# A change to a kernel

A Trainium2 kernel in Tile for eight cores. Each change is traced through the code before it is run; then its result is given, and at the end why.

## The inputs

From the reference program:

~~~python
D_MODEL = 1024
BATCH = 1
SEQ = 512
DEPTH = 1
CHUNK = 128
SGU_HEADS = 8
SGU_HEAD_DIM = D_MODEL // SGU_HEADS
SGU_WIDTH = SGU_HEADS * SGU_HEAD_DIM
POOL_WINDOWS = (2, 4, 8, 16)
POOL_GROUPS = len(POOL_WINDOWS)
POOL_WIDTH = D_MODEL
POOL_GROUP_DIM = POOL_WIDTH // POOL_GROUPS
N_BRANCHES = 2
SPLIT_SGU = 2 * SGU_WIDTH
SPLIT_POOL = SPLIT_SGU + POOL_WIDTH
IN_WIDTH = SPLIT_POOL + N_BRANCHES * D_MODEL
N_EXPERTS = 16
N_EXPERT_GROUPS = 4
EXPERTS_PER_GROUP = N_EXPERTS // N_EXPERT_GROUPS
TOP_K = 2
D_EXPERT = D_MODEL // 2
N_MOD = 6
EPS = 1e-6
kernel_name = 'hybrid_sgu_pool_grouped_moe_adaln'
_drawn_inputs = setup_float32
def setup_float32(seed: int = 0) -> dict:
    key = jax.random.key(0)
    ks = jax.random.split(key, 24)
    f32 = jnp.float32
    nrm = lambda k, shape, s: jax.random.normal(k, shape, f32) * s
    L, D = DEPTH, D_MODEL
    return {
        'x': nrm(ks[0], (BATCH, SEQ, D), 1.0),
        'c': nrm(ks[1], (BATCH, D), 1.0),
        'w_ada': nrm(ks[2], (L, D, N_MOD * D), 0.5 * D ** -0.5),
        'b_ada': nrm(ks[3], (L, N_MOD * D), 0.02),
        'norm_mix_g': 1.0 + nrm(ks[4], (L, D), 0.02),
        'w_in': nrm(ks[5], (L, D, IN_WIDTH), D ** -0.5),
        'v_norm_g': 1.0 + nrm(ks[6], (L, SGU_WIDTH), 0.02),
        'sgu_w': nrm(ks[7], (L, SGU_HEADS, CHUNK, CHUNK), CHUNK ** -0.5),
        'sgu_b': 1.0 + nrm(ks[8], (L, SGU_HEADS, CHUNK), 0.1),
        'pool_w': nrm(ks[9], (L, POOL_GROUPS, POOL_GROUP_DIM, POOL_GROUP_DIM), POOL_GROUP_DIM ** -0.5),
        'pool_scale': 1.0 + nrm(ks[10], (L, POOL_WIDTH), 0.1),
        'w_branch_a': nrm(ks[11], (L, SGU_WIDTH, D), SGU_WIDTH ** -0.5),
        'w_branch_b': nrm(ks[12], (L, POOL_WIDTH, D), POOL_WIDTH ** -0.5),
        'w_out': nrm(ks[13], (L, D, D), D ** -0.5),
        'norm_ffn_g': 1.0 + nrm(ks[14], (L, D), 0.02),
        'router_w': nrm(ks[15], (D, N_EXPERTS), D ** -0.5),
        'router_bias': nrm(ks[16], (N_EXPERTS,), 0.01),
        'w_exp_gate': nrm(ks[17], (L, N_EXPERTS, D, D_EXPERT), D ** -0.5),
        'w_exp_up': nrm(ks[18], (L, N_EXPERTS, D, D_EXPERT), D ** -0.5),
        'w_exp_down': nrm(ks[19], (L, N_EXPERTS, D_EXPERT, D), D_EXPERT ** -0.5),
        'final_norm_g': 1.0 + nrm(ks[20], (D,), 0.02),
    }
def setup_float32(seed=0):
    import zlib
    import numpy as np
    out = dict(_drawn_inputs(seed))
    spreads = {}
    factors = {'norm_mix_g': 6.159,
     'v_norm_g': 17.753,
     'final_norm_g': 8.116,
     'norm_ffn_g': 8.0,
     'router_bias': 4.248}
    for name, (base, spread) in spreads.items():
        noise = np.random.default_rng([zlib.crc32(name.encode()), seed]).standard_normal(out[name].shape)
        drawn = base * np.exp(spread * noise) if base else spread * noise
        out[name] = jnp.asarray(drawn.astype(out[name].dtype))
    for name, factor in factors.items():
        out[name] = (out[name] * factor).astype(out[name].dtype)
    return out
def setup_inputs():
    return {k: jnp.asarray(v).astype(jnp.bfloat16) for k, v in setup_float32(0).items()}
~~~

## The kernel

This version passes the check below. Parts that the changes do not touch are left out, as marked.

~~~python
import numpy as np
import ml_dtypes
from contextlib import ExitStack
import concourse.bass as bass
from concourse import mybir
AF = mybir.ActivationFunctionType
OP = mybir.AluOpType
AX = mybir.AxisListType
BF = mybir.dt.bfloat16
F32 = mybir.dt.float32
# ... lines 11 to 16 stand in the diff
NS = 4 * C
def input_shard_spec():
    return {
        "c": (None, ALL),
        "w_ada": (None, ALL, None),
        "norm_ffn_g": (None, ALL),
        "v_norm_g": (None, ALL),
        "sgu_w": (None, ALL, None, None),
        "sgu_b": (None, ALL, None),
        "pool_w": (None, QUAD, None, "hbm"),
        "pool_scale": (None, ALL),
        "w_branch_a": (None, None, ALL),
        "w_branch_b": (None, None, ALL),
        "w_out": (None, None, ALL),
        "router_w": (ALL, None),
        "w_exp_gate": (None, QUAD, None, "hbm"),
        "w_exp_up": (None, QUAD, None, "hbm"),
        "w_exp_down": (None, QUAD, "hbm", None),
        "final_norm_g": (ALL,),
    }
def _const_tables():
    bf = ml_dtypes.bfloat16
    i = np.arange(128)
    ident = np.eye(128, dtype=np.float32)
    causal_t = (i[:, None] <= i[None, :]).astype(np.float32)
    before = (i[:, None] < i[None, :]).astype(np.float32)
    ones = np.ones((128, 128), np.float32)
    mats = np.concatenate([ident, causal_t, before, ones], axis=1).astype(bf)
    band = np.zeros((4, 128, 4, 128), np.float32)
    for g, w in enumerate((2, 4, 8, 16)):
        d = i[None, :] - i[:, None]
        inside = ((d >= 0) & (d < w)).astype(np.float32)
        first = inside / np.minimum(i + 1, w)[None, :].astype(np.float32) - ident
        hi = first.astype(bf).astype(np.float32)
        band[g, :, 0] = hi
        band[g, :, 1] = first - hi
        band[g, :, 2] = inside / w - ident
        dp = d + 128
        band[g, :, 3] = ((dp >= 0) & (dp < w)).astype(np.float32) / w
    band = band.reshape(4 * 128, 512).astype(bf)
    iota = np.broadcast_to(np.arange(1, NS + 1), (128, NS)).astype(np.float16)
    tie = np.tile([4, 3, 2, 1], 4)
    low = (np.arange(4)[None, :] < np.arange(4)[:, None]).astype(np.float32).reshape(-1)
    small = np.concatenate([tie, low, np.tile(C * np.arange(4) + 1, 4)]).astype(np.float32)
# ... lines 61 to 76 stand in the diff
    pm = es.enter_context(tc.psum_pool(name="pm", bufs=5))
    pt = es.enter_context(tc.psum_pool(name="pt", bufs=2))
    psm = es.enter_context(tc.psum_pool(name="psm", bufs=1))
    def mm_tile(shape=(128, 512), name="mm", dtype=F32):
# ... lines 81 to 99 stand in the diff
    w_v, w_p, w_u, w_ga, w_gb = (
        win_tile(nm, n) for nm, n in (("w_v", 128), ("w_p", 256), ("w_u", 128), ("w_ga", 128), ("w_gb", 128))
    )
    hh8 = sb.tile([128, 8, 512], BF, name="hh8", tag="hh8")
# ... lines 104 to 166 stand in the diff
    r_st = sb.tile([128, 8, 24], F32, name="r_st")
    r_yb = sb.tile([128, 8, 1024], BF, name="r_yb")
    r_ya = sb.tile([128, 8, 1024], BF, name="r_ya")
    r_mg = [sb.tile([128, 8, 512], BF, name=f"r_mg{i}") for i in range(2)]
    r_rt = sb.tile([128, 8, 84], F32, name="r_rt")
    r_x = sb.tile([128, 8, C], BF, name="r_x")
    r_y = sb.tile([128, 8, C], BF, name="r_y")
    r_o = [sb.tile([128, 8, 130], F32, name=f"r_o{i}") for i in range(2)]
    shared = [r_mod, r_m2, r_st, r_yb, r_ya, *r_mg, r_rt, r_x, r_y, *r_o]
    class Exchange:
        def __init__(self, cc, tiles):
            self.cc, self.sem = cc, {id(t): s for t, s in zip(tiles, cc.sems)}
# ... lines 179 to 183 left out
        def gather(self, dst, src):
            self.run(dst, src, repeat="R p f -> S p R f")
        def gather_pj(self, dst, src):
            self.run(dst, src, repeat="R (q j) f -> S (R q) (j f)", sizes={"j": 8})
        def alltoall(self, dst, src):
            self.run(dst, src, rearrange="R p (S d) -> S p R d")
        def alltoall_pj(self, dst, src):
            self.run(dst, src, rearrange="R (q j) (S f) -> S (R q) (j f)", sizes={"j": 8, "S": 8})
    main = es.enter_context(
        tc.collective(replica_groups=GROUP, shared_outs=[t[:] for t in shared], sems=len(shared))
    )
    ex = Exchange(main, shared)
    mhalf = sb.tile([128, 4], F32, name="mhalf")
    G.memset(mhalf[:], -0.5)
    ones32 = sb.tile([128, 128], F32, name="ones32")
    G.memset(ones32[:], 1.0)
    def rsqrt(dst, src, n):
# ... lines 201 to 206 stand in the diff
    V.scalar_tensor_tensor(cact[:], cth[:], 1.0, cT[:], OP.add, OP.mult)
    cact2 = sb.tile([128, 2], F16, name="cact2")
    V.tensor_scalar(cact2[:, 0:1], cact[:], 0.5, None, OP.mult)
    V.scalar_tensor_tensor(cact2[:, 1:2], cact[:], 0.5, cact2[:, 0:1], OP.mult, OP.subtract)
    ps_md = sm_tile([128, 16, 2], "ps_md")
    for m in range(2):
        w = wada[:, m * 1024 : (m + 1) * 1024].rearrange("p (q j) -> p j q", j=8)
# ... lines 214 to 221 stand in the diff
    for ch in range(4):
        if ch % 2 == 0:
            S.activation(junk[:], x[:, ch, :], AF.Square, accum_out=ssx[:, ch : ch + 1])
        else:
            V.scalar_tensor_tensor(
                junk2[:], x[:, ch, :], 1.0, x[:, ch, :], OP.mult, OP.mult, accum_out=ssx[:, ch : ch + 1]
            )
    msx = sb.tile([128, 4], F32, name="msx")
# ... lines 230 to 235 stand in the diff
    amix = sb.tile([128, 8], F32, name="amix")
    V.scalar_tensor_tensor(amix[:], mod1[:, 8:16], 1.0, gmix[:], OP.add, OP.mult)
# ... lines 238 to 251 stand in the diff
            T.matmul(
# ... lines 253 to 298 stand in the diff
            for k in range(8):
                for i, h in enumerate((hh, hl)):
                    T.matmul(
                        o, h[k][:, ch * 128 : (ch + 1) * 128], w_p[:, k, :],
                        start=(k == 0 and i == 0), stop=(k == 7 and i == 1),
                    )
            S.activation(pTh[:, ch, :], o, AF.Copy, scale=rstdx[:, ch : ch + 1])
            V.scalar_tensor_tensor(pTl[:, ch, :], o, rstdx[:, ch : ch + 1], pTh[:, ch, :], OP.mult, OP.subtract)
    def chan_major(w):
        ps = mm_tile()
        for k in range(8):
# ... lines 310 to 316 stand in the diff
        n = slice(a * 128, (a + 1) * 128)
        for ch in range(4):
            o = ps[:, ch * 128 : (ch + 1) * 128]
            if ch == 0:
                seq = [(pTh[:, 0, n], 0), (pTl[:, 0, n], 0), (pTh[:, 0, n], 1)]
            else:
                seq = [(t[:, ch - d, n], 2 + d) for d in range(2) for t in (pTh, pTl)]
            for i, (l, b) in enumerate(seq):
                T.matmul(o, l, band[:, b, :], start=(i == 0), stop=(i == len(seq) - 1))
        qh = sb.tile([128, 512], BF, name=f"qh{a}")
        S.activation(qh[:], ps[:], AF.Copy)
# ... lines 328 to 403 stand in the diff
    shf, gf = mod[:, 1:2], mod[:, 3:4]
    gmh = sb.tile([128, 1], F32, name="gmh")
    V.tensor_scalar(gmh[:], mod[:, 0:1], 0.5, None, OP.mult)
    gp = sb.tile([128, 1], F32, name="gp")
    V.scalar_tensor_tensor(gp[:], mod[:, 2:3], 1.0, gffn, OP.add, OP.mult)
    rw32 = sb.tile([128, 2, 16], F32, name="rw32")
    V.tensor_copy(rw32[:, 0, :], rw[:])
# ... lines 411 to 452 stand in the diff
        for k in range(8):
            for i in range(2):
                r = r_mg[hf][:, k, i * 256 : (i + 1) * 256]
                T.matmul(ps_o[:], wo[:, k, :], lo16(r) if i else r, start=(k == 0 and i == 0), stop=(k == 7 and i == 1))
        V.scalar_tensor_tensor(x1[:, c], ps_o[:], gmh[:], xT[:, c], OP.mult, OP.add)
        S.activation(sq[:, c], x1[:, c], AF.Square)
    ps_r = sm_tile([128, 84], "ps_r")
    T.matmul(ps_r[:, 68:84], shb[:], rw32[:, 0, :], start=True, stop=True)
    for ch in range(4):
        c = slice(ch * 128, (ch + 1) * 128)
        T.matmul(ps_r[:, ch * 17 : ch * 17 + 16], x1[:, c], rw32[:, 1, :], start=True, stop=True)
        T.matmul(ps_r[:, ch * 17 + 16 : ch * 17 + 17], sq[:, c], ones32[:, 0:1], start=True, stop=True)
# ... lines 465 to 471 stand in the diff
        T.matmul(ps_x2[:, c], x1[:, c], ident32[:], start=(ch == 0), stop=(ch == 3), skip_group_check=True)
    R = sb.tile([128, 84], F32, name="R")
    V.tensor_reduce(R[:], r_rt[:].rearrange("p r f -> p f r"), axis=AX.X, op=OP.add)
    Rc = R[:, 0:68].rearrange("p (c e) -> p c e", c=4)
    def t4(name, n=4, dt=F32):
        return sb.tile([128, 4, n], dt, name=name)
    ms2 = sb.tile([128, 4], F32, name="ms2")
    V.tensor_scalar(ms2[:], Rc[:, :, 16], 1.0 / 1024, EPS, OP.mult, OP.add)
    rstd2 = sb.tile([128, 4], F32, name="rstd2")
    rsqrt(rstd2[:], ms2[:], 4)
    lg = t4("lg", 16)
    V.tensor_tensor(lg[:], Rc[:, :, 0:16], rstd2[:].unsqueeze(2).to_broadcast([128, 4, 16]), OP.mult)
    V.tensor_tensor(lg[:], lg[:], R[:, 68:84].unsqueeze(1).to_broadcast([128, 4, 16]), OP.add)
    mx = sb.tile([128, 4], F32, name="mx")
    V.tensor_reduce(mx[:], lg[:], axis=AX.X, op=OP.max)
    V.tensor_tensor(lg[:], lg[:], mx[:].unsqueeze(2).to_broadcast([128, 4, 16]), OP.subtract)
    ez = t4("ez", 16)
    S.activation(ez[:], lg[:], AF.Exp)
    sm = sb.tile([128, 4], F32, name="sm_")
    V.tensor_reduce(sm[:], ez[:], axis=AX.X, op=OP.add)
    V.reciprocal(sm[:], sm[:])
    pr = t4("pr", 16)
    V.tensor_tensor(pr[:], ez[:], sm[:].unsqueeze(2).to_broadcast([128, 4, 16]), OP.mult)
    sel = t4("sel", 16)
    V.tensor_tensor(sel[:], pr[:], rbias[:].unsqueeze(1).to_broadcast([128, 4, 16]), OP.add)
# ... lines 497 to 509 left out
    V.tensor_tensor(score[:], t1[:], t2[:], OP.add)
    score4 = score[:].rearrange("p (c g) -> p c g", c=4)
    gm = sb.tile([128, 4], F32, name="gm")
    V.tensor_reduce(gm[:], score4, axis=AX.X, op=OP.max)
    eq = t4("eq")
    V.tensor_tensor(eq[:], score4, gm[:].unsqueeze(2).to_broadcast([128, 4, 4]), OP.is_equal)
    V.tensor_tensor(eq[:], eq[:], c_tie.rearrange("p (c g) -> p c g", c=4), OP.mult)
    V.tensor_reduce(gm[:], eq[:], axis=AX.X, op=OP.max)
    M = t4("M")
    V.tensor_tensor(M[:], eq[:], gm[:].unsqueeze(2).to_broadcast([128, 4, 4]), OP.is_equal)
# ... lines 520 to 523 left out
    V.memset(Mp[:, 0, :], 0.0)
    for ch in range(3):
        V.tensor_tensor(Mp[:, ch + 1, :], Mp[:, ch, :], Mb[:, ch * 4 : ch * 4 + 4], OP.add)
    ps_k = sm_tile([128, 16], "ps_k")
    T.matmul(ps_k[:], before, Mb[:], start=True, stop=False)
    T.matmul(ps_k[:], ones, Mp[:].rearrange("p c g -> p (c g)"), start=False, stop=True)
    Q = sb.tile([128, 16], F32, name="Q")
    Mv = sb.tile([128, 16], F32, name="Mv")
    V.scalar_tensor_tensor(Mv[:], ps_k[:], float(C), Mf, OP.is_lt, OP.mult)
    V.tensor_tensor(Q[:], ps_k[:], c_base, OP.add)
    V.tensor_tensor(Q[:], Q[:], Mv[:], OP.mult)
    slot = sb.tile([128, 4], F32, name="slot")
# ... lines 536 to 542 stand in the diff
            x1n[:, ch, :], ps_x2[:, ch * 128 : (ch + 1) * 128], AF.Copy, scale=rstd2[:, ch : ch + 1]
        )
    xs = sb.tile([128, 4, 2, C], BF, name="xs")
    for i in range(2):
        ps = mm_tile((128, 2, C))
        for ch in range(4):
            T.matmul(
                ps[:], x1n[:, ch, :], P[:, ch, i * 2 * C : (i + 1) * 2 * C], start=(ch == 0), stop=(ch == 3)
            )
        V.tensor_scalar(xs[:, 2 * i : 2 * i + 2, 0, :], ps[:], gp[:], shf, OP.mult, OP.add)
        S.activation(xs[:, 2 * i : 2 * i + 2, 1, :], ps[:], AF.Identity, scale=gp[:], bias=shf)
    ex.alltoall_pj(r_x, xs[:].rearrange("p g h c -> p (g h c)"))
    tmp = sb.tile([128, 16, 4], F32, name="tmp")
    selg, pg = t4("selg"), t4("pg")
    Mx = Mf.unsqueeze(2).to_broadcast([128, 16, 4])
    for src, dst in ((sel, selg), (pr, pg)):
        V.tensor_tensor(tmp[:], src[:].rearrange("p c (g e) -> p (c g) e", g=4), Mx, OP.mult)
        V.tensor_reduce(dst[:], tmp[:].rearrange("p (c g) e -> p c e g", c=4), axis=AX.X, op=OP.add)
    ca = sb.tile([128, 4, 4, 4], F32, name="ca")
    cb = sb.tile([128, 4, 4, 4], F32, name="cb")
    other = selg[:].unsqueeze(2).to_broadcast([128, 4, 4, 4])
    mine = selg[:].unsqueeze(3).to_broadcast([128, 4, 4, 4])
    V.tensor_tensor(ca[:], other, mine, OP.is_equal)
    lowb = c_low.rearrange("p (a b) -> p a b", a=4).unsqueeze(1).to_broadcast([128, 4, 4, 4])
    V.tensor_tensor(ca[:], ca[:], lowb, OP.mult)
    V.tensor_tensor(cb[:], other, mine, OP.is_gt)
    V.tensor_tensor(ca[:], ca[:], cb[:], OP.add)
    rk = t4("rk")
    V.tensor_reduce(rk[:], ca[:], axis=AX.X, op=OP.add)
# ... lines 572 to 574 left out
    V.tensor_reduce(cs[:], cw[:], axis=AX.X, op=OP.add)
    V.reciprocal(cs[:], cs[:])
    cwb = t4("cwb", 4, BF)
    V.tensor_tensor(cwb[:], cw[:], cs[:].unsqueeze(2).to_broadcast([128, 4, 4]), OP.mult)
    cwr = sb.tile([128, 4, C], BF, name="cwr")
    Pg = P[:].rearrange("p a (g c) -> p a g c", g=4)
    tgrp = tpid // 2
    for e in range(4):
        ps = mm_tile((128, C))
        for ch in range(4):
            T.matmul(
                ps[:], cwb[:, ch, e : e + 1].to_broadcast([128, 128]),
                Pg[:, ch, bass.ds(tgrp, 1), :].rearrange("p o c -> p (o c)"), start=(ch == 0), stop=(ch == 3),
            )
        if e % 2:
            S.activation(cwr[:, e, :], ps[:], AF.Copy)
        else:
            V.tensor_copy(cwr[:, e, :], ps[:])
    dg2 = sb.tile([128, 4, 128], F32, name="dg2", tag="f0")
    for ch in range(4):
        G.tensor_scalar(dg2[:, ch, :], ident, slot[:, ch : ch + 1], None, OP.mult)
    ps_w = mm_tile()
    T.matmul(ps_w[:], ones32[:], dg2[:].rearrange("p a b -> p (a b)"), start=True, stop=True)
    srow = sb.tile([128, 512], F16, name="srow")
    V.tensor_copy(srow[:], ps_w[:])
    PT = sb.tile([128, 5, 512], BF, name="PT")
    for t in range(5):
        V.tensor_scalar(PT[:, t, :], srow[:], c_pi[:, t : t + 1], None, OP.is_equal)
    aT = []
    for e in range(4):
        for a in range(2):
            ps = mm_tile((128, 2, C))
            for i in range(2):
                for k in range(8):
                    T.matmul(
                        ps[:, i, :], wgu[e][:, i, k, a * 128 : (a + 1) * 128], r_x[:, k, :], start=(k == 0), stop=(k == 7)
                    )
            sgl = wk.tile([128, C], BF, name="sgl")
            S.activation(sgl[:], ps[:, 0, :], AF.Silu)
            su = wk.tile([128, C], BF, name="su")
            V.tensor_tensor(su[:], sgl[:], ps[:, 1, :], OP.mult)
            act = sb.tile([128, C], BF, name=f"act{e}{a}")
            V.tensor_tensor(act[:], su[:], cwr[:, e, :], OP.mult)
            aT.append(act)
    yt = sb.tile([128, 8, C], BF, name="yt")
    for i, (d0, n) in enumerate(((0, 3), (3, 3), (6, 2))):
        py = mm_tile((128, n, C))
        for d in range(n):
            for k in range(8):
                T.matmul(
                    py[:, d, :], wd[k // 2][:, k % 2, (d0 + d) * 128 : (d0 + d + 1) * 128], aT[k][:],
                    start=(k == 0), stop=(k == 7),
                )
        if i == 1:
            S.activation(yt[:, d0 : d0 + n, :], py[:], AF.Copy)
        else:
            V.tensor_copy(yt[:, d0 : d0 + n, :], py[:])
    ex.alltoall(r_y, yt[:].rearrange("p s c -> p (s c)"))
    ys = sb.tile([128, 4, C], BF, name="ys")
    ry = r_y[:].rearrange("p (g h) c -> p g h c", h=2)
    V.tensor_tensor(ys[:], ry[:, :, 0, :], ry[:, :, 1, :], OP.add)
    ysf = ys[:].rearrange("p g c -> p (g c)")
    ysT = sb.tile([128, 5, 128], BF, name="ysT")
    pz = mm_tile((128, 4, 128))
    for t in range(4):
        T.matmul(pz[:, t, :], ysf[:, t * 128 : (t + 1) * 128], gfd[:], start=True, stop=True)
    V.tensor_copy(ysT[:, 0:4, :], pz[:])
    pz = mm_tile((128, 128))
    T.matmul(pz[:], ysf[:, 512:640], gfd[:], start=True, stop=True)
    S.activation(ysT[:, 4, :], pz[:], AF.Copy)
    for ch in range(4):
        c = slice(ch * 128, (ch + 1) * 128)
        for t in range(5):
            T.matmul(
                ps_x2[:, c], PT[:, t, c], ysT[:, t, :], start=False, stop=(t == 4), skip_group_check=True
            )
    fin = ex
    for hf in range(2):
        snd = sb.tile([128, 2, 65], F32, name=f"snd{hf}")
        for i in range(2):
            c = slice((hf * 2 + i) * 128, (hf * 2 + i + 1) * 128)
            jk = wk.tile([128, 128], BF, name="jk")
            S.activation(jk[:], ps_x2[:, c], AF.Square, accum_out=snd[:, i, 64:65])
            V.tensor_tensor(snd[:, i, 0:64].bitcast(BF), ps_x2[:, c], fgrow[:], OP.mult)
        fin.gather(r_o[hf], snd[:].rearrange("p a b -> p (a b)"))
        ro = r_o[hf][:].rearrange("p r (a b) -> p r a b", a=2)
        sso = sb.tile([128, 2], F32, name=f"sso{hf}")
        V.tensor_reduce(sso[:], ro[:, :, :, 64].rearrange("p r a -> p a r"), axis=AX.X, op=OP.add)
        V.tensor_scalar(sso[:], sso[:], 1.0 / 1024, EPS, OP.mult, OP.add)
        rso = sb.tile([128, 2], F32, name=f"rso{hf}")
        rsqrt(rso[:], sso[:], 2)
        for i in range(2):
            ch = hf * 2 + i
# ... lines 668 to 670 left out
    es.close()
~~~

## The check

Each version is built for the chip and then run in the instruction-level simulator with its race detector on. The run must end, and the outputs must be finite and agree with the reference within bounds. A version can fail by a data race, a semaphore race, a deadlock, NaN or inf, wrong values, a read of memory that it has not written, or a refusal by the build. The simulator fills memory that was never written with NaN and refuses most reads of bytes that still belong to an earlier tile. Tile gives a tile its slot at its first write; tiles of one tag take their slots in the order in which the code first writes them, while other ready work may be reordered; a deadlock over slots is found when the kernel is built.

## Change 1, to the kernel above

~~~diff
--- before.py
+++ after.py
@@ -11,6 +11,7 @@
 F16 = mybir.dt.float16
 GROUP = [list(range(8))]
 EPS = 1e-6
+SYNC = mybir.DependencyInfo(mybir.DependencyClass.Sync, mybir.DependencyReason.DATA)
 ALL = ("core_a", "core_b", "hbm")
 QUAD = ("core_a", "core_b")
 C = 160
@@ -61,16 +62,15 @@
     small = np.concatenate(
         [np.broadcast_to(small, (128, small.size)), i[:, None] + 128 * np.arange(5)[None, :] + 1], axis=1
     ).astype(np.float32)
-    return mats, band, iota, np.ascontiguousarray(small)
+    bits = [a.view(np.uint16) for a in (mats, np.ascontiguousarray(iota), np.ascontiguousarray(small))]
+    return np.ascontiguousarray(np.concatenate(bits, axis=1)).view(bf), band
 def kernel(tc, ins, outs):
     nc = tc.nc
     V, S, T, G = nc.vector, nc.scalar, nc.tensor, nc.gpsimd
     out = outs[0]
-    mats_np, band_np, iota_np, small_np = _const_tables()
-    mats_d = nc.inline_tensor(mats_np, name="mats_c")
+    tab_np, band_np = _const_tables()
+    tab_d = nc.inline_tensor(tab_np, name="tab_c")
     band_d = nc.inline_tensor(band_np, name="band_c")
-    iota_d = nc.inline_tensor(iota_np, name="iota_c")
-    small_d = nc.inline_tensor(small_np, name="small_c")
     es = ExitStack()
     sb = es.enter_context(tc.sbuf_pool(name="sb", bufs=1))
     wk = es.enter_context(tc.sbuf_pool(name="wk", bufs=2))
@@ -81,19 +81,32 @@
         return pm.tile(list(shape), dtype, name=name, tag="mm")
     def sm_tile(shape, name):
         return psm.tile(list(shape), F32, name=name, tag="sm")
+    def after(dma, *insts):
+        for i in insts:
+            tc.add_manual_dep(dma.ins, i.ins.name, SYNC, reason="load order")
+        return dma
+    S.preload_act_table(AF.Gelu_apprx_tanh)
     cT = sb.tile([128, 1], BF, name="cT")
     nc.sync.dma_start(cT[:], ins["c"][0, :].rearrange("(p o) -> p o", o=1))
     wada = sb.tile([128, 6144], BF, name="wada", tag="wada")
     nc.sync.dma_start(wada[:, 0:2048], ins["w_ada"][0, :, 0:2048])
-    mats = sb.tile([128, 512], BF, name="mats")
-    nc.scalar.dma_start(mats[:], mats_d[:, :])
-    ident, causal_t, before, ones = (mats[:, k * 128 : (k + 1) * 128] for k in range(4))
     x = sb.tile([128, 4, 1024], BF, name="x", tag="big0")
     for ch in range(4):
-        nc.scalar.dma_start(x[:, ch, :], ins["x"][0, ch * 128 : (ch + 1) * 128, :])
+        S.dma_start(x[:, ch, :], ins["x"][0, ch * 128 : (ch + 1) * 128, :])
+    tab = sb.tile([128, 1258], BF, name="tab")
+    nc.sync.dma_start(tab[:, 0:128], tab_d[:, 0:128])
+    ident, causal_t, before, ones = (tab[:, k * 128 : (k + 1) * 128] for k in range(4))
+    iota = tab[:, 512:1152].bitcast(F16)
+    small = tab[:, 1152:1258].bitcast(F32)
+    c_tie, c_low, c_base, c_pi = small[:, 0:16], small[:, 16:32], small[:, 32:48], small[:, 48:53]
+    bmix = sb.tile([128, 2, 8], BF, name="bmix")
+    nc.sync.dma_start(bmix[:], ins["b_ada"][0, 0:2048].rearrange("(m p j) -> p m j", m=2, j=8))
+    gmix = sb.tile([128, 8], BF, name="gmix")
+    nc.sync.dma_start(gmix[:], ins["norm_mix_g"][0, :].rearrange("(p j) -> p j", j=8))
     pid = nc.sync.partition_id()
     grp = pid // 2
     tpid = T.partition_id()
+    tgrp = tpid // 2
     win_v = ins["w_in"][0, :, :].rearrange("(p j) e -> p j e", j=8)
     def win_tile(name, n):
         return sb.tile([128, 8, n], BF, name=name, tag=name)
@@ -104,63 +117,58 @@
     hl8 = sb.tile([128, 8, 512], F16, name="hl8", tag="hl8")
     hh = [hh8[:, j, :] for j in range(8)]
     hl = [hl8[:, j, :] for j in range(8)]
-    nc.sync.dma_start(w_v[:], win_v[:, :, bass.ds(pid * 128 + 1024, 128)])
-    bmix = sb.tile([128, 2, 8], BF, name="bmix")
-    nc.scalar.dma_start(bmix[:], ins["b_ada"][0, 0:2048].rearrange("(m p j) -> p m j", m=2, j=8))
-    gmix = sb.tile([128, 8], BF, name="gmix")
-    nc.scalar.dma_start(gmix[:], ins["norm_mix_g"][0, :].rearrange("(p j) -> p j", j=8))
-    nc.sync.dma_start(w_p[:], win_v[:, :, bass.ds(grp * 256 + 2048, 256)])
     band = sb.tile([128, 4, 128], BF, name="band")
-    nc.sync.dma_start(band[:], band_d[bass.ds(grp * 128, 128), :].rearrange("p (k q) -> p k q", k=4))
     wpool = sb.tile([128, 2, 128], BF, name="wpool")
-    nc.scalar.dma_start(wpool[:], ins["pool_w"][0, 0, :, :].rearrange("(j p) e -> p j e", p=128))
-    nc.sync.dma_start(w_u[:], win_v[:, :, bass.ds(pid * 128, 128)])
-    rows = sb.tile([7, 128], BF, name="rows")
-    nc.scalar.dma_start(rows[0:1, :], ins["v_norm_g"][:, :])
-    nc.scalar.dma_start(rows[1:2, :], ins["pool_scale"][:, :])
-    nc.scalar.dma_start(rows[2:3, :], ins["norm_ffn_g"][:, :])
-    nc.sync.dma_start(
-        rows[3:7, :], ins["b_ada"][0, 2048:6144].rearrange("(m q) -> m q", m=4)[:, bass.ds(pid * 128, 128)]
-    )
+    rows2 = sb.tile([2, 128], BF, name="rows2")
+    rows5 = sb.tile([5, 128], BF, name="rows5")
     sguw = sb.tile([128, 128], BF, name="sguw")
-    nc.scalar.dma_start(sguw[:], ins["sgu_w"][0, 0, :, :])
     sgub = sb.tile([128, 128], BF, name="sgub")
-    nc.scalar.dma_start(sgub[:], ins["sgu_b"][0, 0, :].partition_broadcast(128))
-    nc.sync.dma_start(w_ga[:], win_v[:, :, bass.ds(pid * 128 + 3072, 128)])
-    nc.sync.dma_start(w_gb[:], win_v[:, :, bass.ds(pid * 128 + 4096, 128)])
-    nc.sync.dma_start(wada[:, 2048:6144], ins["w_ada"][0, :, 2048:6144])
-    def load_kp(name):
-        t = sb.tile([128, 8, 128], BF, name="w_" + name)
-        nc.scalar.dma_start(t[:], ins[name][0, :, :].rearrange("(p j) e -> p j e", j=8))
-        return t
-    wb = load_kp("w_branch_b")
-    wa = load_kp("w_branch_a")
-    wo = load_kp("w_out")
-    small = sb.tile([128, 53], F32, name="small")
-    nc.scalar.dma_start(small[:], small_d[:, :])
-    c_tie, c_low, c_base, c_pi = small[:, 0:16], small[:, 16:32], small[:, 32:48], small[:, 48:53]
+    wb, wa, wo = (sb.tile([128, 8, 128], BF, name=nm) for nm in ("wb", "wa", "wo"))
     rw = sb.tile([128, 16], BF, name="rw")
-    nc.scalar.dma_start(rw[:], ins["router_w"][:, :])
     rbias = sb.tile([128, 16], BF, name="rbias")
-    nc.scalar.dma_start(rbias[:], ins["router_bias"][:].partition_broadcast(128))
     fgrow = sb.tile([128, 128], BF, name="fgrow")
-    nc.scalar.dma_start(fgrow[:], ins["final_norm_g"][:].partition_broadcast(128))
-    iota = sb.tile([128, NS], F16, name="iota")
-    nc.scalar.dma_start(iota[:], iota_d[:, :])
-    wgu = {}
-    def load_gate_up(es_, tag=None):
-        t = sb.tile([128, len(es_), 2, 8, 256], BF, name=f"wgu{es_[0]}", tag=tag or f"wgu{es_[0]}")
-        for n, e in enumerate(es_):
-            for i, nm in enumerate(("w_exp_gate", "w_exp_up")):
-                V.memset(t[:, n, i, 0, 0:1], 0.0)
-                nc.sync.dma_start(t[:, n, i], ins[nm][0, e, :, :].rearrange("(p j) f -> p j f", j=8))
-            wgu[e] = t[:, n]
-    wd = {}
-    def load_down(es_, tag):
+    def load_win(t, col, *deps):
+        return after(nc.sync.dma_start(t[:], win_v[:, :, bass.ds(col, t.shape[2])]), *deps)
+    def load_kp(t, name, *deps):
+        return after(nc.sync.dma_start(t[:], ins[name][0, :, :].rearrange("(p j) e -> p j e", j=8)), *deps)
+    def loads_1(dep):
+        load_win(w_v, pid * 128 + 1024, dep)
+        load_win(w_p, grp * 256 + 2048)
+        load_win(w_u, pid * 128)
+    def loads_2(dep):
+        after(
+            nc.sync.dma_start(band[:], band_d[bass.ds(grp * 128, 128), :].rearrange("p (k q) -> p k q", k=4)), dep
+        )
+        nc.sync.dma_start(tab[:, 128:], tab_d[:, 128:])
+        nc.sync.dma_start(sguw[:], ins["sgu_w"][0, 0, :, :])
+        nc.sync.dma_start(sgub[:], ins["sgu_b"][0, 0, :].partition_broadcast(128))
+        nc.sync.dma_start(rows2[0:1, :], ins["v_norm_g"][:, :])
+        nc.sync.dma_start(rows2[1:2, :], ins["pool_scale"][:, :])
+        nc.sync.dma_start(wpool[:], ins["pool_w"][0, 0, :, :].rearrange("(j p) e -> p j e", p=128))
+        load_win(w_ga, pid * 128 + 3072)
+        load_win(w_gb, pid * 128 + 4096)
+        load_kp(wa, "w_branch_a")
+        load_kp(wb, "w_branch_b")
+        nc.sync.dma_start(wada[:, 2048:6144], ins["w_ada"][0, :, 2048:6144])
+    def loads_3(dep):
+        after(load_kp(wo, "w_out"), dep)
+        nc.sync.dma_start(rows5[0:1, :], ins["norm_ffn_g"][:, :])
+        nc.sync.dma_start(
+            rows5[1:5, :], ins["b_ada"][0, 2048:6144].rearrange("(m q) -> m q", m=4)[:, bass.ds(pid * 128, 128)]
+        )
+        nc.sync.dma_start(rw[:], ins["router_w"][:, :])
+        nc.sync.dma_start(rbias[:], ins["router_bias"][:].partition_broadcast(128))
+        nc.sync.dma_start(fgrow[:], ins["final_norm_g"][:].partition_broadcast(128))
+    wgu, wd = {}, {}
+    def load_gate_up(e, *deps, tag=None):
+        t = sb.tile([128, 2, 8, 256], BF, name=f"wgu{e}", tag=tag or f"wgu{e}")
+        for i, nm in enumerate(("w_exp_gate", "w_exp_up")):
+            after(nc.sync.dma_start(t[:, i], ins[nm][0, e, :, :].rearrange("(p j) f -> p j f", j=8)), *deps)
+        wgu[e] = t
+    def load_down(es_, tag, *deps):
         t = sb.tile([128, len(es_), 2, 1024], BF, name=f"wd{es_[0]}", tag=tag)
         for n, e in enumerate(es_):
-            V.memset(t[:, n, 0, 0:1], 0.0)
-            nc.sync.dma_start(t[:, n], ins["w_exp_down"][0, e, :, :].rearrange("(a p) d -> p a d", p=128))
+            after(nc.sync.dma_start(t[:, n], ins["w_exp_down"][0, e, :, :].rearrange("(a p) d -> p a d", p=128)), *deps)
             wd[e] = t[:, n]
     r_mod = sb.tile([128, 8, 16], F32, name="r_mod")
     r_m2 = sb.tile([128, 8, 4], F32, name="r_m2")
@@ -201,6 +209,8 @@
         G.tensor_tensor(dst, src, mhalf[:, 0:n], OP.pow)
     def lo16(ap):
         return ap.bitcast(F16)
+    E = mybir.EngineType
+    es.enter_context(tc.manual_schedule(engines={E.PE, E.Activation, E.DVE, E.Pool, E.SP}))
     cth = sb.tile([128, 1], F32, name="cth")
     S.activation(cth[:], cT[:], AF.Tanh, scale=0.5)
     cact = sb.tile([128, 1], F32, name="cact")
@@ -214,8 +224,9 @@
         for j in range(8):
             T.matmul(ps_md[:, m * 8 + j, :], w[:, j, :], cact2[:], start=True, stop=True)
     mods = sb.tile([128, 16], F32, name="mods")
-    V.tensor_reduce(mods[:], ps_md[:], axis=AX.X, op=OP.add)
+    got_mods = V.tensor_reduce(mods[:], ps_md[:], axis=AX.X, op=OP.add)
     ex.gather(r_mod, mods[:])
+    loads_1(got_mods)
     ssx = sb.tile([128, 4], F32, name="ssx")
     junk = sb.tile([128, 1024], BF, name="junk", tag="f2")
     junk2 = sb.tile([128, 1024], BF, name="junk2", tag="ug")
@@ -230,6 +241,9 @@
     V.tensor_scalar(msx[:], ssx[:], 1.0 / 1024, EPS, OP.mult, OP.add)
     rstdx = sb.tile([128, 4], F32, name="rstdx")
     rsqrt(rstdx[:], msx[:], 4)
+    dg = sb.tile([128, 4, 128], F32, name="dg", tag="f1")
+    for ch in range(4):
+        G.tensor_scalar(dg[:, ch, :], ident, rstdx[:, ch : ch + 1], None, OP.mult)
     mod1 = sb.tile([128, 16], F32, name="mod1")
     V.tensor_reduce(mod1[:], r_mod[:].rearrange("p r f -> p f r"), axis=AX.X, op=OP.add)
     V.tensor_tensor(mod1[:], mod1[:], bmix[:].rearrange("p m j -> p (m j)"), OP.add)
@@ -238,14 +252,30 @@
     sh2 = sb.tile([128, 8, 2], F16, name="sh2")
     V.tensor_copy(sh2[:, :, 0], mod1[:, 0:8])
     V.tensor_tensor(sh2[:, :, 1], mod1[:, 0:8], sh2[:, :, 0], OP.subtract)
-    for j in range(8):
-        ps = pt.tile([128, 512], BF, name="tp", tag="tp")
-        for ch in range(4):
-            T.transpose(
-                ps[:, ch * 128 : (ch + 1) * 128], x[:, ch, :].rearrange("t (p j) -> t j p", j=8)[:, j, :], ident
-            )
-        S.activation(hh[j], ps[:], AF.Copy, scale=amix[:, j : j + 1])
-        V.scalar_tensor_tensor(hl[j], ps[:], amix[:, j : j + 1], hh[j], OP.mult, OP.subtract)
+    ps_v = mm_tile()
+    vb = sb.tile([128, 128], F32, name="vb")
+    def x_transposed(jp):
+        ps = pt.tile([128, 2, 512], BF, name="tp", tag="tp")
+        for a in range(2):
+            j = 2 * jp + a
+            for ch in range(4):
+                T.transpose(
+                    ps[:, a, ch * 128 : (ch + 1) * 128],
+                    x[:, ch, :].rearrange("t (p j) -> t j p", j=8)[:, j, :], ident,
+                )
+            S.activation(hh[j], ps[:, a, :], AF.Copy, scale=amix[:, j : j + 1])
+            V.scalar_tensor_tensor(hl[j], ps[:, a, :], amix[:, j : j + 1], hh[j], OP.mult, OP.subtract)
+    def v_part(jp):
+        for k in (2 * jp, 2 * jp + 1):
+            for i, h in enumerate((hh, hl)):
+                for ch in range(4):
+                    c = slice(ch * 128, (ch + 1) * 128)
+                    T.matmul(
+                        ps_v[:, c], h[k][:, c], w_v[:, k, :],
+                        start=(k == 0 and i == 0 and ch == 0), stop=(k == 7 and i == 1), skip_group_check=True,
+                    )
+    x_transposed(0)
+    x_transposed(1)
     ps_vb = sm_tile([128, 128], "ps_vb")
     for k in range(8):
         for i in range(2):
@@ -253,46 +283,29 @@
                 ps_vb[:], sh2[:, k, i : i + 1].to_broadcast([128, 128]), w_v[:, k, :],
                 start=(k == 0 and i == 0), stop=(k == 7 and i == 1),
             )
-    vb = sb.tile([128, 128], F32, name="vb")
+    v_part(0)
+    x_transposed(2)
+    v_part(1)
+    x_transposed(3)
     S.activation(vb[:], ps_vb[:], AF.Copy)
-    ps_v = mm_tile()
-    for k in range(8):
-        for i, h in enumerate((hh, hl)):
-            for ch in range(4):
-                c = slice(ch * 128, (ch + 1) * 128)
-                T.matmul(
-                    ps_v[:, c], h[k][:, c], w_v[:, k, :],
-                    start=(k == 0 and i == 0 and ch == 0), stop=(k == 7 and i == 1), skip_group_check=True,
-                )
+    v_part(2)
+    v_part(3)
     vpre = sb.tile([128, 4, 128], F32, name="vpre", tag="f0")
+    vg = sb.tile([128, 4, 128], F32, name="vg", tag="vg")
+    st = sb.tile([128, 24], F32, name="st")
     for ch in range(4):
         V.scalar_tensor_tensor(
             vpre[:, ch, :], ps_v[:, ch * 128 : (ch + 1) * 128], rstdx[:, ch : ch + 1], vb[:], OP.mult, OP.add
         )
-    vg = sb.tile([128, 4, 128], F32, name="vg", tag="vg")
-    S.activation(vg[:].rearrange("p a b -> p (a b)"), vpre[:].rearrange("p a b -> p (a b)"), AF.Gelu_apprx_tanh)
-    st = sb.tile([128, 24], F32, name="st")
-    for ch in range(4):
-        V.bn_stats(st[:, ch * 6 : ch * 6 + 6], vg[:, ch, :])
+        if ch % 2:
+            S.activation(vg[:, ch - 1 : ch + 1, :], vpre[:, ch - 1 : ch + 1, :], AF.Gelu_apprx_tanh)
+    for ch in range(4):
+        got_st = V.bn_stats(st[:, ch * 6 : ch * 6 + 6], vg[:, ch, :])
     ex.gather(r_st, st[:])
-    dg = sb.tile([128, 4, 128], F32, name="dg", tag="f1")
-    for ch in range(4):
-        G.tensor_scalar(dg[:, ch, :], ident, rstdx[:, ch : ch + 1], None, OP.mult)
-    ps_rr = mm_tile()
-    T.matmul(ps_rr[:], ones32[:], dg[:].rearrange("p a b -> p (a b)"), start=True, stop=True)
-    rrow = sb.tile([128, 512], F32, name="rrow", tag="rrow")
-    S.activation(rrow[:], ps_rr[:], AF.Copy)
-    ps_sc = sm_tile([128, 3, 2], "ps_sc")
-    for n, w in enumerate((w_u, w_ga, w_gb)):
-        for k in range(8):
-            T.matmul(ps_sc[:, n, :], w[:, k, :], sh2[:, k, :], start=(k == 0), stop=(k == 7))
-    scol = sb.tile([128, 3], F32, name="scol")
-    V.tensor_reduce(scol[:], ps_sc[:], axis=AX.X, op=OP.add)
-    scolh = sb.tile([128, 3], F32, name="scolh")
-    V.tensor_scalar(scolh[:], scol[:], 0.5, None, OP.mult)
+    loads_2(got_st)
     pTh = sb.tile([128, 4, 256], BF, name="pTh", tag="pTh")
     pTl = sb.tile([128, 4, 256], F16, name="pTl", tag="pTl")
-    for cp in range(2):
+    def pool_in(cp):
         ps = mm_tile()
         for ch in (2 * cp, 2 * cp + 1):
             o = ps[:, (ch % 2) * 256 : (ch % 2) * 256 + 256]
@@ -310,7 +323,63 @@
             for i, h in enumerate((hh, hl)):
                 T.matmul(ps[:], w[:, k, :], h[k], start=(k == 0 and i == 0), stop=(k == 7 and i == 1))
         return ps
+    pool_in(0)
+    ps_rr = mm_tile()
+    T.matmul(ps_rr[:], ones32[:], dg[:].rearrange("p a b -> p (a b)"), start=True, stop=True)
+    rrow = sb.tile([128, 512], F32, name="rrow", tag="rrow")
+    S.activation(rrow[:], ps_rr[:], AF.Copy)
+    ps_sc = sm_tile([128, 3, 2], "ps_sc")
+    def shift_col(n, w):
+        for k in range(8):
+            T.matmul(ps_sc[:, n, :], w[:, k, :], sh2[:, k, :], start=(k == 0), stop=(k == 7))
+    shift_col(0, w_u)
+    scol = sb.tile([128, 3], F32, name="scol")
+    V.tensor_tensor(scol[:, 0:1], ps_sc[:, 0, 0:1], ps_sc[:, 0, 1:2], OP.add)
+    mv = sb.tile([128, 4, 2], F32, name="mv")
+    for ch in range(4):
+        V.bn_aggr(mv[:, ch, :], r_st[:, :, ch * 6 : ch * 6 + 6])
+    vv = sb.tile([128, 4], F32, name="vv")
+    V.tensor_scalar(vv[:], mv[:, :, 1], EPS, None, OP.add)
+    rstdv = sb.tile([128, 4], F32, name="rstdv")
+    rsqrt(rstdv[:], vv[:], 4)
+    vn = sb.tile([128, 4, 128], F32, name="vn", tag="f0")
+    vnh = sb.tile([128, 4, 128], BF, name="vnh")
+    vnl = sb.tile([128, 4, 128], F16, name="vnl")
+    for ch in range(4):
+        V.tensor_scalar(vn[:, ch, :], vg[:, ch, :], mv[:, ch, 0:1], rstdv[:, ch : ch + 1], OP.subtract, OP.mult)
+    S.activation(vnh[:], vn[:], AF.Copy)
+    V.tensor_tensor(vnl[:], vn[:], vnh[:], OP.subtract)
     ps_u = chan_major(w_u)
+    upre = sb.tile([128, 512], F32, name="upre", tag="f1")
+    V.tensor_tensor(upre[:], ps_u[:], rrow[:], OP.mult)
+    ug = sb.tile([128, 512], F32, name="ug", tag="ug")
+    S.activation(ug[:], upre[:], AF.Gelu_apprx_tanh, bias=scol[:, 0:1])
+    prow2 = psm.tile([128, 2], BF, name="prow2", tag="sm")
+    pw = pt.tile([128, 128], BF, name="pw", tag="tp")
+    T.transpose(pw[:], sguw[:], ident)
+    wsT = sb.tile([128, 128], BF, name="wsT")
+    V.tensor_tensor(wsT[:], pw[:], causal_t, OP.mult)
+    T.transpose(prow2[:], rows2[:], ident[0:2, 0:2])
+    cols2 = sb.tile([128, 2], F32, name="cols2")
+    V.tensor_copy(cols2[:], prow2[:])
+    vng, psc = cols2[:, 0:1], cols2[:, 1:2]
+    ps_s = mm_tile()
+    for ch in range(4):
+        o = ps_s[:, ch * 128 : (ch + 1) * 128]
+        T.matmul(o, vnh[:, ch, :], wsT[:], start=True, stop=False)
+        T.matmul(o, vnl[:, ch, :], wsT[:], start=False, stop=True)
+    sg = sb.tile([128, 512], F32, name="sg", tag="f2")
+    V.scalar_tensor_tensor(
+        sg[:].rearrange("p (a b) -> p a b", a=4), ps_s[:].rearrange("p (a b) -> p a b", a=4), vng,
+        sgub[:].unsqueeze(1).to_broadcast([128, 4, 128]), OP.mult, OP.add,
+    )
+    V.tensor_tensor(sg[:], sg[:], ug[:], OP.mult)
+    ya = sb.tile([128, 1024], BF, name="ya")
+    S.activation(ya[:, 0:512], sg[:], AF.Copy)
+    got_ya = V.tensor_tensor(lo16(ya[:, 512:1024]), sg[:], ya[:, 0:512], OP.subtract)
+    ex.gather_pj(r_ya, ya[:])
+    loads_3(got_ya)
+    pool_in(1)
     pool_hl = []
     for a in range(2):
         ps = mm_tile()
@@ -328,76 +397,60 @@
         ql = sb.tile([128, 512], F16, name=f"ql{a}")
         V.tensor_tensor(ql[:], ps[:], qh[:], OP.subtract)
         pool_hl.append((qh, ql))
-    prow = psm.tile([128, 7], BF, name="prow", tag="sm")
-    T.transpose(prow[:], rows[:], ident[0:7, 0:7])
-    cols = sb.tile([128, 7], F32, name="cols")
-    V.tensor_copy(cols[:], prow[:])
-    vng, psc, gffn, bown = cols[:, 0:1], cols[:, 1:2], cols[:, 2:3], cols[:, 3:7]
+    ps_sc = sm_tile([128, 3, 2], "ps_sc")
+    shift_col(1, w_ga)
+    shift_col(2, w_gb)
+    V.tensor_reduce(scol[:, 1:3], ps_sc[:, 1:3, :], axis=AX.X, op=OP.add)
+    V.tensor_scalar(scol[:, 1:3], scol[:, 1:3], 0.5, None, OP.mult)
+    ps_ga = chan_major(w_ga)
     ps_m = mm_tile()
     for a in range(2):
         for i in range(2):
             T.matmul(ps_m[:], wpool[:, a, :], pool_hl[a][i][:], start=(a == 0 and i == 0), stop=(a == 1 and i == 1))
     yb = sb.tile([128, 1024], BF, name="yb")
     S.activation(yb[:, 0:512], ps_m[:], AF.Copy, scale=psc)
-    V.scalar_tensor_tensor(lo16(yb[:, 512:1024]), ps_m[:], psc, yb[:, 0:512], OP.mult, OP.subtract)
+    got_yb = V.scalar_tensor_tensor(lo16(yb[:, 512:1024]), ps_m[:], psc, yb[:, 0:512], OP.mult, OP.subtract)
     ex.gather_pj(r_yb, yb[:])
-    load_gate_up([0])
-    upre = sb.tile([128, 512], F32, name="upre", tag="f1")
-    V.tensor_tensor(upre[:], ps_u[:], rrow[:], OP.mult)
-    ug = sb.tile([128, 512], F32, name="ug", tag="ug")
-    S.activation(ug[:], upre[:], AF.Gelu_apprx_tanh, bias=scol[:, 0:1])
-    pw = pt.tile([128, 128], BF, name="pw", tag="tp")
-    T.transpose(pw[:], sguw[:], ident)
-    wsT = sb.tile([128, 128], BF, name="wsT")
-    V.tensor_tensor(wsT[:], pw[:], causal_t, OP.mult)
-    mv = sb.tile([128, 4, 2], F32, name="mv")
-    for ch in range(4):
-        V.bn_aggr(mv[:, ch, :], r_st[:, :, ch * 6 : ch * 6 + 6])
-    vv = sb.tile([128, 4], F32, name="vv")
-    V.tensor_scalar(vv[:], mv[:, :, 1], EPS, None, OP.add)
-    rstdv = sb.tile([128, 4], F32, name="rstdv")
-    rsqrt(rstdv[:], vv[:], 4)
-    vn = sb.tile([128, 4, 128], F32, name="vn", tag="f0")
-    vnh = sb.tile([128, 4, 128], BF, name="vnh")
-    vnl = sb.tile([128, 4, 128], F16, name="vnl")
-    for ch in range(4):
-        V.tensor_scalar(vn[:, ch, :], vg[:, ch, :], mv[:, ch, 0:1], rstdv[:, ch : ch + 1], OP.subtract, OP.mult)
-    S.activation(vnh[:], vn[:], AF.Copy)
-    V.tensor_tensor(vnl[:], vn[:], vnh[:], OP.subtract)
-    ps_s = mm_tile()
-    for ch in range(4):
-        o = ps_s[:, ch * 128 : (ch + 1) * 128]
-        T.matmul(o, vnh[:, ch, :], wsT[:], start=True, stop=False)
-        T.matmul(o, vnl[:, ch, :], wsT[:], start=False, stop=True)
-    sg = sb.tile([128, 512], F32, name="sg", tag="f2")
-    V.scalar_tensor_tensor(
-        sg[:].rearrange("p (a b) -> p a b", a=4), ps_s[:].rearrange("p (a b) -> p a b", a=4), vng,
-        sgub[:].unsqueeze(1).to_broadcast([128, 4, 128]), OP.mult, OP.add,
-    )
-    V.tensor_tensor(sg[:], sg[:], ug[:], OP.mult)
-    ya = sb.tile([128, 1024], BF, name="ya")
-    S.activation(ya[:, 0:512], sg[:], AF.Copy)
-    V.tensor_tensor(lo16(ya[:, 512:1024]), sg[:], ya[:, 0:512], OP.subtract)
-    ex.gather_pj(r_ya, ya[:])
-    load_gate_up([1])
-    gates = []
-    for n, w in enumerate((w_ga, w_gb)):
-        ps = chan_major(w)
+    load_gate_up(0, got_yb)
+    load_gate_up(1, got_yb)
+    load_down([3], "w_p", got_yb)
+    def gate(n, ps):
         pre = sb.tile([128, 512], F32, name=f"gpre{n}", tag=f"f{n}")
         V.tensor_tensor(pre[:], ps[:], rrow[:], OP.mult)
         t = sb.tile([128, 512], F32, name=f"gate{n}")
-        S.activation(t[:], pre[:], AF.Tanh, scale=0.5, bias=scolh[:, n + 1 : n + 2])
-        gates.append(t)
-    ta, tb = gates
+        S.activation(t[:], pre[:], AF.Tanh, scale=0.5, bias=scol[:, n + 1 : n + 2])
+        return t
+    ta = gate(0, ps_ga)
+    ps_gb = chan_major(w_gb)
+    tb = gate(1, ps_gb)
+    S.preload_act_table(AF.Exp)
     ps_m2 = sm_tile([128, 8, 4, 2], "ps_m2")
     for s in range(8):
         for m in range(4):
             w0 = 2048 + m * 1024 + s * 128
             T.matmul(ps_m2[:, s, m, :], wada[:, w0 : w0 + 128], cact2[:], start=True, stop=True)
     mods2 = sb.tile([128, 32], F32, name="mods2")
-    V.tensor_reduce(mods2[:], ps_m2[:].rearrange("p s m i -> p (s m) i"), axis=AX.X, op=OP.add)
+    got_m2 = V.tensor_reduce(mods2[:], ps_m2[:].rearrange("p s m i -> p (s m) i"), axis=AX.X, op=OP.add)
     ex.alltoall(r_m2, mods2[:])
-    load_gate_up([2], tag="hh8")
+    load_gate_up(2, got_m2, tag="hh8")
+    load_gate_up(3, got_m2, tag="hl8")
+    prow5 = psm.tile([128, 5], BF, name="prow5", tag="sm")
+    T.transpose(prow5[:], rows5[:], ident[0:5, 0:5])
+    cols5 = sb.tile([128, 5], F32, name="cols5")
+    V.tensor_copy(cols5[:], prow5[:])
+    gffn, bown = cols5[:, 0:1], cols5[:, 1:5]
+    ps_x = pt.tile([128, 512], BF, name="ps_x", tag="tp")
+    for ch in range(4):
+        T.transpose(ps_x[:, ch * 128 : (ch + 1) * 128], x[:, ch, bass.ds(tpid * 128, 128)], ident)
+    xT = sb.tile([128, 512], BF, name="xT")
+    S.activation(xT[:], ps_x[:], AF.Copy)
+    ps_a = mm_tile()
+    for k in range(8):
+        for i in range(2):
+            r = r_ya[:, k, i * 512 : (i + 1) * 512]
+            T.matmul(ps_a[:], wa[:, k, :], lo16(r) if i else r, start=(k == 0 and i == 0), stop=(k == 7 and i == 1))
+    m2 = sb.tile([128, 512], F32, name="m2", tag="f2")
+    V.scalar_tensor_tensor(m2[:], ta[:], 1.0, ps_a[:], OP.add, OP.mult)
     mod = sb.tile([128, 4], F32, name="mod")
     V.tensor_reduce(mod[:], r_m2[:].rearrange("p r f -> p f r"), axis=AX.X, op=OP.add)
     V.tensor_tensor(mod[:], mod[:], bown, OP.add)
@@ -411,42 +464,28 @@
     V.tensor_scalar(rw32[:, 1, :], rw[:], gp[:], None, OP.mult)
     shb = sb.tile([128, 128], F32, name="shb")
     V.tensor_scalar(shb[:], ones, shf, None, OP.mult)
+    x1 = sb.tile([128, 512], F32, name="x1", tag="vg")
+    sq = sb.tile([128, 512], F32, name="sq", tag="rrow")
+    for hf in range(2):
+        c = slice(hf * 256, (hf + 1) * 256)
+        ps_b = mm_tile((128, 256))
+        for k in range(8):
+            for i in range(2):
+                r = r_yb[:, k, i * 512 + hf * 256 : i * 512 + (hf + 1) * 256]
+                T.matmul(ps_b[:], wb[:, k, :], lo16(r) if i else r, start=(k == 0 and i == 0), stop=(k == 7 and i == 1))
+        m1 = sb.tile([128, 256], F32, name=f"m1_{hf}")
+        V.scalar_tensor_tensor(m1[:], tb[:, c], 1.0, ps_b[:], OP.add, OP.mult)
+        V.tensor_tensor(m1[:], m1[:], m2[:, c], OP.add)
+        mg = sb.tile([128, 512], BF, name=f"mg{hf}")
+        S.activation(mg[:, 0:256], m1[:], AF.Copy)
+        got_mg = V.tensor_tensor(lo16(mg[:, 256:512]), m1[:], mg[:, 0:256], OP.subtract)
+        ex.gather_pj(r_mg[hf], mg[:])
+        if hf:
+            load_down([0, 1, 2], "wada", got_mg)
     ident32 = sb.tile([128, 128], F32, name="ident32")
     G.tensor_copy(ident32[:], ident)
     gfd = sb.tile([128, 128], BF, name="gfd")
     G.tensor_scalar(gfd[:], ident, gf, None, OP.mult)
-    ps_x = pt.tile([128, 512], BF, name="ps_x", tag="tp")
-    for ch in range(4):
-        T.transpose(ps_x[:, ch * 128 : (ch + 1) * 128], x[:, ch, bass.ds(tpid * 128, 128)], ident)
-    xT = sb.tile([128, 512], BF, name="xT")
-    V.tensor_copy(xT[:], ps_x[:])
-    ps_b = mm_tile()
-    for k in range(8):
-        for i in range(2):
-            r = r_yb[:, k, i * 512 : (i + 1) * 512]
-            T.matmul(ps_b[:], wb[:, k, :], lo16(r) if i else r, start=(k == 0 and i == 0), stop=(k == 7 and i == 1))
-    m2 = sb.tile([128, 512], F32, name="m2", tag="f2")
-    V.scalar_tensor_tensor(m2[:], tb[:], 1.0, ps_b[:], OP.add, OP.mult)
-    x1 = sb.tile([128, 512], F32, name="x1", tag="vg")
-    sq = sb.tile([128, 512], F32, name="sq", tag="rrow")
-    for hf in range(2):
-        c = slice(hf * 256, (hf + 1) * 256)
-        ps_a = mm_tile((128, 256))
-        for k in range(8):
-            for i in range(2):
-                r = r_ya[:, k, i * 512 + hf * 256 : i * 512 + (hf + 1) * 256]
-                T.matmul(ps_a[:], wa[:, k, :], lo16(r) if i else r, start=(k == 0 and i == 0), stop=(k == 7 and i == 1))
-        m1 = sb.tile([128, 256], F32, name=f"m1_{hf}")
-        V.scalar_tensor_tensor(m1[:], ta[:, c], 1.0, ps_a[:], OP.add, OP.mult)
-        V.tensor_tensor(m1[:], m1[:], m2[:, c], OP.add)
-        mg = sb.tile([128, 512], BF, name=f"mg{hf}")
-        S.activation(mg[:, 0:256], m1[:], AF.Copy)
-        V.tensor_tensor(lo16(mg[:, 256:512]), m1[:], mg[:, 0:256], OP.subtract)
-        ex.gather_pj(r_mg[hf], mg[:])
-        if hf == 0:
-            load_gate_up([3], tag="hl8")
-        else:
-            load_down([0, 1, 2], "wada")
     for hf in range(2):
         c = slice(hf * 256, (hf + 1) * 256)
         ps_o = mm_tile((128, 256))
@@ -465,7 +504,6 @@
     rt = sb.tile([128, 84], F32, name="rt")
     V.tensor_copy(rt[:], ps_r[:])
     ex.gather(r_rt, rt[:])
-    load_down([3], "w_p")
     ps_x2 = mm_tile(name="ps_x2")
     for ch in range(4):
         c = slice(ch * 128, (ch + 1) * 128)
@@ -536,7 +574,7 @@
     V.tensor_reduce(slot[:], Q[:].rearrange("p (c g) -> p c g", c=4), axis=AX.X, op=OP.add)
     P = sb.tile([128, 4, NS], BF, name="P", tag="big0")
     for ch in range(4):
-        V.tensor_scalar(P[:, ch, :], iota[:], slot[:, ch : ch + 1], None, OP.is_equal)
+        V.tensor_scalar(P[:, ch, :], iota, slot[:, ch : ch + 1], None, OP.is_equal)
     x1n = sb.tile([128, 4, 128], BF, name="x1n")
     for ch in range(4):
         S.activation(
~~~

### Trace

1. The hunks in order.
   - `SYNC` dependency constant.
   - `_const_tables` packs mats, iota and small into one bf16 table. `tab` is [128, 1258], with views `ident`, `iota` and `small`.
   - `after` helper, table preload, and loads moved to the SP queue.
   - Loads split into `loads_1`, `loads_2` and `loads_3`. `rows` is split into `rows2` and `rows5`. `load_gate_up` and `load_down` lose their memsets and gain deps.
   - `manual_schedule` over five engines.
   - `dg` moves up. The x transposes become pairs in `tp` tiles [128,2,512], interleaved with `v_part`.
   - Gelu is split in two, and `pool_in` and `shift_col` become functions.
   - The SGU block moves before the second pool half, with `ps_sc` made twice in tag `sm`.
   - Branch a is computed whole and branch b in halves. `wd3` moves earlier. `iota[:]` becomes `iota`.

2. Packed table. mats gives 512 columns. iota has 640 fp16 values, so columns 512:1152. small has 53 fp32 values, 106 halves, so 1152:1258.
   - The start bytes are 1024 and 2304. Both are multiples of 4, so the bitcasts are aligned.
   - Could the halves be NaN bit patterns when seen as bf16? The float values are small integers such as 4.0 = 0x40800000, and iota tops out at 0x6100, below 0x7f80. No.

3. Who writes `tab` before its reads? `tab[:, 0:128]` is loaded at the top on SP, before `dg` and the transposes read `ident`. `tab[:, 128:]` comes in `loads_2`, traced before `causal_t` (wsT), `ones` (shb), `before`, `iota` and `c_*` are read. The two writes are disjoint and together cover all 1258 columns.

4. SP order under the manual schedule: does a load wait on something that needs a later load?
   - `loads_1(got_mods)` needs cT and wada[0:2048], already issued.
   - `loads_2(got_st)` needs st, hence `w_v`, which is in `loads_1`.
   - `loads_3(got_ya)` needs sguw, sgub, rows2 and w_u, all in `loads_1` or `loads_2`.
   - `got_yb` needs band, wpool, psc (rows2) and w_p: earlier.
   - `got_m2` needs wada[2048:6144], from `loads_2`.
   - `got_mg` needs wa and wb, from `loads_2`. `rows5` and `wo` come from `loads_3`.
   No cycle on this queue.

5. Reused SBUF tags.
   - `wd3` takes `w_p`: 1·2·1024 = 2048 elements against 8·256 = 2048. The last reader, `pool_in(1)`, is traced earlier.
   - `wgu2` takes `hh8` and `wgu3` takes `hl8`: 2·8·256 = 4096 against 8·512 = 4096. The last reader, `chan_major(w_gb)`, precedes `ps_m2`.
   - wd[0..2] take `wada`: 6144 each. The last read is `ps_m2`.
   - f0: vpre, vn, gpre0, dg2. f1: dg, upre, gpre1. f2: junk, sg, m2. Each predecessor's last reader is written before the successor, so program order satisfies every release.
   - `wgu[e]` is now the whole [128,2,8,256] tile, which matches `wgu[e][:, i, k, ...]`.
   - The removed memsets wrote one element that the DMA then overwrote, so no data is lost.

6. PSUM tag `mm`, five slots: ps_v, pool_in(0), ps_rr, ps_u, ps_s, pool_in(1), two pool tiles, ps_ga, ps_m, ps_gb, ps_a.
   - The sixth needs ps_v, freed by vpre. The seventh needs pool_in(0), freed by pTh/pTl. The ninth, ps_ga, needs ps_u, freed by upre.
   - ps_m needs ps_s, freed by sg. ps_gb needs pool_in(1).
   - Later `ps_x2` holds one slot and four rotate, with at most two live.

7. Tag `sm`, one slot: ps_md, ps_vb, ps_sc, prow2, ps_sc again, ps_m2, prow5, ps_r, ps_k.
   - ps_vb is first written after `got_mods` has read ps_md. ps_sc waits for the `vb` copy.
   - prow2 is first written by its transpose, after scol's add in the code.
   - The second ps_sc is written after `cols2`. `shift_col` looks up `ps_sc` when called, so calls 1 and 2 hit the new tile. The reduce reads only `[:, 1:3, :]`, both written, and does not touch the unwritten column 0.

8. Tag `tp`. [128,2,512] bf16 is 2048 bytes, exactly one bank. Could PE write half a=1 while ACT or DVE reads half a=0? Both touch one tensor in one bank, and Tile serialises such cross-engine pairs. Pair 2 reuses pair 0's slot after hl[1] has been computed, which precedes it on every engine.

9. `ps_v` interleaving. Only k=0, i=0, ch=0 has start. It clears the bank's bits; ch 1–3 at k=0 then find clear bits and overwrite. k=1 (`v_part(0)`), k=4 (`v_part(2)`) and k=7 add. ps_vb and the tp tiles live in other banks, so no `first_mm` clears these bits midway.

10. Gelu halves: at ch=1 slices 0:2 are written, at ch=3 slices 2:4. All four reach bn_stats.

11. New operands: `V.tensor_tensor(scol[:, 0:1], ps_sc[:, 0, 0:1], ps_sc[:, 0, 1:2], OP.add)`. Both tensor inputs are in PSUM. The Trainium skill's PSUM page states that a VectorE instruction may take at most one tensor input from PSUM, and that the second is read as zeros with no error reported.
   - What would be lost? Column 1 is the product with `sh2[:, :, 1]`, the fp16 residual of the shift, about 2^-11 of the main part at most.
   - So scol[:,0] would move by roughly 2^-12 relative, as a bias into a gelu whose result is later rounded. That is far below bf16 input noise, and finite.
   - Whether the build refuses the form is not shown by any printed line. The skill describes silent behaviour here, so this stays an open risk for H rather than a finding.

12. Branch swap. Before, m2 used tb·ps_b whole and m1 used ta·ps_a in halves; now m2 is (ta+1)·ps_a and m1 is (tb+1)·ps_b. The sum is symmetric.
   - The r_yb slice `i*512 + hf*256` matches the hi|lo layout.
   - gate(n) uses scol[:, n+1], halved in place after ug's bias column 0, a different column.

13. rows2 and rows5. The transposes use ident[0:2,0:2] and ident[0:5,0:5]. The odd count of 5 zeroes the half-word after the output, outside prow5's five elements. gffn is column 0 and bown columns 1:5, matching the load order.

14. The body of `Exchange.run` is left out, so its engine and waits cannot be traced. Each gather keeps its own destination tile and semaphore from `zip(tiles, cc.sems)`, used once each. Reordering r_ya before r_yb therefore shares no count.

15. Weighing. Program order satisfies every slot release and load dependency, every moved read has its writer earlier, and the values agree. The riskiest new access is the add of two PSUM columns: even with the second column read as zeros, only a 2^-11 residual goes missing. A refusal of that operand pair at build is the main remaining way to fail. The forecast is a pass.

Verdict before the run: it passes the check (chance of passing: 62 in 100).

### Result

The version was refused by the build.

~~~text
AssertionError: tensor_tensor: in0 and in1 cannot both be in PSUM; an instruction reads at most one non-scalar input from PSUM (copy one to SBUF first)
~~~

## Trying a fix

Step 11 of the trace already found this fault: `in0` and `in1` of the message are `ps_sc[:, 0, 0:1]` and `ps_sc[:, 0, 1:2]`, two tensor inputs of one `V.tensor_tensor`, both in PSUM. The repair here sums them from one PSUM input.

~~~diff
--- before.py
+++ after.py
@@ -335,5 +335,5 @@
     shift_col(0, w_u)
     scol = sb.tile([128, 3], F32, name="scol")
-    V.tensor_tensor(scol[:, 0:1], ps_sc[:, 0, 0:1], ps_sc[:, 0, 1:2], OP.add)
+    V.tensor_reduce(scol[:, 0:1], ps_sc[:, 0:1, :], axis=AX.X, op=OP.add)
     mv = sb.tile([128, 4, 2], F32, name="mv")
     for ch in range(4):
~~~

`tensor_reduce` takes only `ps_sc[:, 0:1, :]`, so no second PSUM input is left. Both elements were written by `shift_col(0, w_u)`, and the output [128, 1] has the form that the reduce over `ps_sc[:, 1:3, :]` uses. No tile or slot is added. The remaining risk is a second fault that the refusal hid, in the manual order of five engines, the load dependencies or the SBUF total; the other printed VectorE lines show no pair of PSUM inputs. Chance of passing: 77 in 100.

The patched version passed the check.

The run confirms that one reduce over `ps_sc[:, 0:1, :]` satisfies the build, and that no second fault fails this check; the patched version was not run on a chip. The patch cures the fault and gives up no part of the change: column 0 is still formed before the two gate columns. The printed code shows no other place to mend.

## Why change 1 failed

The deciding rule is that a VectorE instruction takes at most one tensor input from PSUM; the Trainium skill's page "PSUM — Partial Sum Buffer" gives it, and the build enforces it whatever the data or the schedule. Before the change, `V.tensor_reduce(scol[:], ps_sc[:], axis=AX.X, op=OP.add)` formed all three sums from a single PSUM input.

On a chip. The build refuses this version, so no program exists and nothing reaches a chip.

The trace in hindsight. Step 11 went wrong, and step 15 built on it. Step 11 quoted the faulty line, saw that "Both tensor inputs are in PSUM" and cited the right rule. It then weighed how small the lost residual would be, and left a refusal as "an open risk for H rather than a finding". That assumed, unchecked, that an operand pair which breaks a stated limit would be built, and treated the page's account of an unreported error as if it spoke for the builder too.

The printed code and the limit that step 11 cited were enough to expect a failure: `sm_tile` takes from `psm`, a `tc.psum_pool`, and the check counts "a refusal by the build" among the ways to fail. The replaced `tensor_reduce` and the one kept for `scol[:, 1:3]` showed the one-input form beside it. The size of the numerical error had no bearing on the verdict.

A recount of the `mm` rotation, the tag sizes and the table columns gives the same numbers as the trace. It named no second fault, and the patched version passed with all of those parts unchanged.

To carry over. When a change gives a VectorE instruction two tensor inputs, as here in place of a reduction over a PSUM tile, check which memory each of them lies in; a pointer scalar does not count. Two PSUM inputs break a stated limit, and that settles the verdict before any estimate of the numerical effect.
